# A change to a kernel

A Trainium2 kernel in Tile. Each change is traced through the code before it is run; then its result is given, and at the end why.

## The inputs

From the reference program:

~~~python
D_MODEL = 1024
BATCH = 1
SEQ = 256
DEPTH = 1
N_MIXERS = 2
N_ATTN_LAYERS = (DEPTH + N_MIXERS - 1) // N_MIXERS
N_FOURIER_LAYERS = DEPTH // N_MIXERS
N_DIFF_HEADS = 8
DIFF_HEAD_DIM = D_MODEL // N_DIFF_HEADS // 2
DIFF_V_DIM = 2 * DIFF_HEAD_DIM
Q_BLOCK = 128
N_FOURIER_GROUPS = 4
FOURIER_GROUP_DIM = D_MODEL // N_FOURIER_GROUPS
N_EXPERT_GROUPS = 4
EXPERTS_PER_GROUP = 4
N_EXPERTS = N_EXPERT_GROUPS * EXPERTS_PER_GROUP
EXPERT_TOP_K = 2
D_EXPERT = D_MODEL // 2
N_ADA = 6
ADA_INIT_SCALE = 0.5
EPS = 1e-6
N_ATTN_HEADS = 8
ATTN_HEAD_DIM = 64
KV_LATENT = 256
N_IDX_HEADS = 8
IDX_HEAD_DIM = 32
TOPK_MAX = 256
N_RWKV_HEADS = 8
RWKV_HEAD_DIM = 64
DECAY_LORA = 64
AAA_LORA = 64
GATE_LORA = 160
N_GROUPS = 4
EXPERTS_PER_GROUP_2 = 8
N_EXPERTS_2 = N_GROUPS * EXPERTS_PER_GROUP_2
D_EXPERT_2 = 512
TOP_K_EXPERTS = 2
NORM_EPS = 1e-6
GN_EPS = 64e-5
ATTN_W = N_ATTN_HEADS * ATTN_HEAD_DIM
RWKV_W = N_RWKV_HEADS * RWKV_HEAD_DIM
IDX_Q_W = N_IDX_HEADS * IDX_HEAD_DIM
def setup_inputs(seed=0):
    out = dict(first_inputs(seed))
    for name, value in second_inputs(seed + 1).items():
        if name != "x":
            out[name + "_2"] = value
    return out
def setup_inputs(seed=0):
    import zlib
    import numpy as np
    out = dict(_drawn_inputs(seed))
    spreads = {}
    factors = {'norm_mix': 6.666,
     'norm_ffn': 4.158,
     'attn_lam_q1': 3.155,
     'attn_lam_k1': 102.712,
     'attn_lam_q2': 6.639,
     'attn_lam_k2': 8.0,
     'attn_subln': 4.716,
     'router_group_b': 8.0,
     'router_expert_b': 7.964,
     'mix_norm_g_2': 4.313,
     'kv_norm_g_2': 28.621,
     'q_norm_g_2': 30.375,
     'k_norm_g_2': 32.938,
     'rwkv_w2_2': 5.41,
     'rwkv_a0_2': 7.459,
     'rwkv_k_k_2': 200.0,
     'rwkv_k_a_2': 8.0,
     'rwkv_ln_w_2': 200.0,
     'rwkv_ln_b_2': 197.439,
     'moe_norm_g_2': 14.388,
     'router_expert_bias_2': 32.474,
     'rwkv_w0_2': 2.686}
    for name, (base, spread) in spreads.items():
        noise = np.random.default_rng([zlib.crc32(name.encode()), seed]).standard_normal(out[name].shape)
        drawn = base * np.exp(spread * noise) if base else spread * noise
        out[name] = __import__('jax').numpy.asarray(drawn.astype(out[name].dtype))
    for name, factor in factors.items():
        out[name] = (out[name] * factor).astype(out[name].dtype)
    return out
~~~

## The kernel

This version passes the check below. Parts that the changes do not touch are left out, as marked.

~~~python
import contextlib
import math
import concourse.bass as bass
import concourse.tile as tile
from concourse import mybir
from concourse.masks import make_identity
F32 = mybir.dt.float32
F32R = mybir.dt.float32r
I32 = mybir.dt.int32
AF = mybir.ActivationFunctionType
ALU = mybir.AluOpType
AX = mybir.AxisListType
PSUM = bass.MemoryType.PSUM
P = 128
D = 1024
S = 256
# ... lines 17 to 23 stand in the diff
def fl(ap):
    return ap.rearrange("p a s -> p (a s)")
PLAN = ("m idx kv l qa0 k0 qa1 k1 r0 r1 v0 v1 ga0 ga1 ga2 ga3 gr0 gr1 gr2 gr3 wba0 wba1 wbr0 wbr1 wob0 "
        "wob1 wob2 wob3")
class Ctx:
    pass
class Units:
    def __init__(self, pool, n):
# ... lines 32 to 40 left out
    def get(self, dt=F32):
        t = self.raw()
        v = t.rearrange("p (k s) -> p k s", s=S)
        return (v if dt == F32 else v.bitcast(dt)), t
class Halves:
# ... lines 46 to 48 left out
    def get(self, s=S):
        if not self.list:
            t = self.units.raw()
            self.list += [(t, 0), (t, 1)]
        t, i = self.list.pop(0)
        v = t[:, 1024 * i:1024 * i + 1024].rearrange("p (k s) -> p k s", s=s)
        self.names[id(v)] = t, i, v
        return v
    def free(self, *vs):
        for v in vs:
            t, i, _ = self.names.pop(id(v))
            for e in self.list:
                if e[0] is t:
                    self.list.remove(e)
                    self.units.give(t)
                    break
            else:
                self.list.append((t, i))
    def close(self):
        assert not self.names and not self.list
class Stream:
# ... lines 70 to 72 left out
    def size(self, n, newest=False):
        while len(self.slots) > n:
            self.units.give(self.slots.pop(-1 if newest else 0))
        self.slots[:0] = [self.units.raw() for _ in range(n - len(self.slots))]
    def grow(self):
        self.slots += [self.units.raw() for _ in range(len(self.units.list))]
# ... lines 79 to 81 left out
    def get(self, name):
        return self.asked.pop(name) if name in self.asked else self.load(name)
    def load(self, name):
        src, k = self.items.pop(name)
        t = self.slots.pop(0)
        self.slots.append(t)
        v = t[:, :src.shape[1]]
        self.nc.sync.dma_start(v, src)
        return v.rearrange("p (k n) -> p k n", k=k)
def run(gen):
    for _ in gen:
        pass
def weave(*gens, fill=None, ratio=0.0, waits=0.0):
    live = [[0.0, i, g, w] for i, (g, w) in enumerate(gens)]
# ... lines 96 to 119 left out
def setup(c, tp):
    nc, cp = c.nc, c.const
    V, G = nc.vector, nc.gpsimd
    c.ident = cp.tile([P, P], F32, name="ident")
    make_identity(nc, c.ident)
    c.ones = cp.tile([P, P], F32, name="ones")
    V.memset(c.ones, 1.0)
    c.c32 = cp.tile([P, 1], F32, name="c32")
    V.memset(c.c32, 1.0 / 32)
    c.o32 = cp.tile([P, P], F32, name="o32")
    V.memset(c.o32, 1.0 / 32)
    c.iota = cp.tile([P, P], F32, name="iota")
    c.iota32 = cp.tile([P, P], F32, name="iota32")
# ... lines 133 to 137 left out
    c.sel = cp.tile([P, 2, 32], F32, name="sel")
    for a in range(2):
        V.tensor_tensor(c.sel[:, a], c.ident[:, 64 * a:64 * a + 32], c.ident[:, 64 * a + 32:64 * a + 64], ALU.add)
    c.tri = cp.tile([P, P], F32, name="tri")
    G.memset(c.tri, 1.0)
    G.affine_select(out=c.tri, in_=c.tri, pattern=[[1, P]], compare_op=ALU.is_gt,
                    fill=0.0, base=0, channel_multiplier=-1)
    c.rev = cp.tile([P, 32], F32, name="rev")
    ri = tp.tile([P, 32], I32, name="rev_i")
    G.iota(ri, pattern=[[-1, 32]], base=64, channel_multiplier=0)
    V.tensor_copy(c.rev, ri)
    di = tp.tile([P, 2, S], I32, name="di")
    G.iota(di, pattern=[[P, 2], [-1, S]], base=0, channel_multiplier=1)
    c.negD = cp.tile([P, 2, S], F32, name="negD")
    V.tensor_copy(c.negD, di)
    V.scalar_tensor_tensor(out=c.negD, in0=c.negD, scalar=-1.0, in1=c.negD, op0=ALU.mult, op1=ALU.min)
# ... lines 154 to 157 left out
def load_late(c, tp):
    nc, cp, I = c.nc, c.const, c.I
    lm = tp.tile([P, 4, 64], F32, name="lm")
    for i, nm in enumerate(["attn_lam_q1", "attn_lam_q2", "attn_lam_k1", "attn_lam_k2"]):
# ... lines 162 to 165 left out
    nc.vector.tensor_reduce(ls, lp, AX.X, ALU.add)
    nc.scalar.activation(ls, ls, AF.Exp)
    c.lam = cp.tile([P, 1], F32, name="lam")
# ... lines 169 to 171 left out
    c.subg = cp.tile([P, 1], F32, name="subg")
    nc.vector.tensor_scalar(c.subg, c.col["subln"], 1.0 - lam_init, None, ALU.mult)
def late_pools(c):
    c.const2 = c.stack.enter_context(c.tc.tile_pool(name="const2", bufs=1))
def load_router1(c):
    nc, cp, I = c.nc, c.const2, c.I
    c.rw1 = cp.tile([P, KD, 20], F32, name="rw1")
    nc.scalar.dma_start(c.rw1.rearrange("p k n -> p (k n)"), I["router1"])
    c.rb1 = cp.tile([P, 20], F32, name="rb1")
    nc.scalar.dma_start(c.rb1, I["router1_b"].partition_broadcast(P))
def masks2(c):
    nc, I = c.nc, c.I
    V, G = nc.vector, nc.gpsimd
# ... lines 185 to 196 left out
    nf = c.col["norm_final"].unsqueeze(2).to_broadcast([P, KD, 16])
    V.tensor_tensor(c.nfw[:, :, 16:32], nf, nf, ALU.mult)
    c.nfsel, ni = c.unf[:, 256:258], c.unf[:, 258:259].bitcast(I32)
    G.iota(ni, pattern=[[0, 1]], base=0, channel_multiplier=1)
# ... lines 201 to 203 left out
    c.zr = [new(2, P) for _ in range(3)]
# ... lines 205 to 213 left out
    i4 = c.ident.rearrange("p (g m) -> p g m", g=4)
    for h in range(2):
        V.tensor_copy(c.hb2[:, :, h], i4[:, :, h:h + 1].to_broadcast([P, 4, 64]))
    c.mlt = new(2, 64)
    G.memset(c.mlt, 1.0)
    for h in range(2):
        for i, op in ((0, ALU.is_gt), (1, ALU.is_ge)):
            G.affine_select(out=c.mlt[H2[h], i], in_=c.mlt[H2[h], i], pattern=[[1, 64]], compare_op=op,
                            fill=0.0, base=0, channel_multiplier=-1)
    c.lev = new(6, 64)
    pi, ti, a, b = (fl(c.zr[0])[:, 64 * i:64 * i + 64].bitcast(I32) for i in range(4))
    G.iota(pi, pattern=[[0, 64]], base=0, channel_multiplier=1)
    G.iota(ti, pattern=[[1, 64]], base=0, channel_multiplier=0)
    V.tensor_scalar(pi, pi, 63, None, ALU.bitwise_and)
    def level(dst, si, ti, l):
        V.tensor_scalar(a, si, l, 1, ALU.logical_shift_right, ALU.bitwise_or)
        V.tensor_scalar(b, ti, l, None, ALU.logical_shift_right)
        V.tensor_tensor(dst, a, b, ALU.is_equal)
        V.tensor_scalar(a, si, l, None, ALU.logical_shift_right)
        V.tensor_tensor(a, a, b, ALU.is_equal)
        V.tensor_tensor(dst, dst, a, ALU.subtract)
        V.tensor_scalar(dst, dst, 0.0, None, ALU.max)
    for l in range(6):
        level(c.lev[:, l], ti, pi, l)
    c.nlev = new(2, 64)
    V.tensor_scalar(c.nlev[:, 0], c.lev[:, 0], -1.0, None, ALU.mult)
# ... lines 240 to 243 left out
    c.eye = c.const2.tile([P, 64], F32, name="eye")
    V.tensor_tensor(c.eye, c.ident[:, 0:64], c.ident[:, 64:128], ALU.add)
# ... lines 246 to 249 left out
    for r in range(4):
        G.tensor_copy(c.rep[32:64, 32 * r:32 * r + 32], c.ident[32:64, 32:64])
    c.cm = new(2, S)
    G.memset(c.cm, 0.0)
    G.affine_select(out=c.cm, in_=c.cm, pattern=[[P, 2], [-1, S]], compare_op=ALU.is_ge,
                    fill=NEG, base=0, channel_multiplier=1)
# ... lines 256 to 262 left out
def setup2(c):
    nc, cp, I = c.nc, c.const2, c.I
    V, G = nc.vector, nc.gpsimd
# ... lines 266 to 304 left out
    ps = bank(c)
# ... lines 306 to 309 left out
    row = c.small.tile([P, 512], F32, name="mvsum", bufs=1)
# ... lines 311 to 315 left out
        row = matvec_rows(c, cond, [c.st.get(nm + "a"), c.st.get(nm + "b")])
# ... lines 317 to 326 left out
    V = nc.vector
# ... lines 328 to 333 left out
    for (_, f), eng in zip(jobs, engs):
# ... lines 335 to 377 left out
        ps = bank(c)
        for i, row in enumerate(rows):
# ... lines 380 to 389 left out
    V = c.nc.vector
    V.tensor_scalar(y.bitcast(I32), v.bitcast(I32), -0.5, float(0x5f3759df), ALU.mult, ALU.add)
    for _ in range(3):
        V.tensor_tensor(z, y, y, ALU.mult)
        V.scalar_tensor_tensor(out=z, in0=z, scalar=-0.5, in1=v, op0=ALU.mult, op1=ALU.mult)
        V.scalar_tensor_tensor(out=y, in0=z, scalar=1.5, in1=y, op0=ALU.add, op1=ALU.mult)
def token_sum(c, sq, kn, pool, w=None, sel=None):
    nc = c.nc
    ps = bank(c)
# ... lines 399 to 421 left out
    ps = bank(c)
# ... lines 423 to 439 left out
def modulated(c, src, rs, A, B, pool, out=None, hi=None, lo=None, ks=range(KD), each=None):
# ... lines 441 to 463 left out
        self.c, self.plan, self.free = c, plan, free
        self.tiles, self.users = {}, {}
# ... lines 466 to 485 left out
    def get(self, name):
        assert self.plan[self.taken][0] == name, (name, self.plan[self.taken])
        self.taken += 1
        self.prepare(self.taken - self.done)
        w = self.tiles.pop(name)
        self.prepare(1)
        return w
# ... lines 493 to 499 left out
        if any(f is u for f in self.free):
# ... lines 501 to 508 left out
def fm3(c, ps, w, c0, n, x, kn=KD):
# ... lines 510 to 514 left out
def fm3g(c, ps, w, c0, n, x, kn=KD):
# ... lines 516 to 521 left out
def fm(c, ps, w, c0, n, x, kn=KD):
# ... lines 523 to 526 left out
    V, A, T = nc.vector, nc.scalar, nc.tensor
    yield -2.0
    ps = bank(c)
# ... lines 530 to 558 left out
    V, A = c.nc.vector, c.nc.scalar
# ... lines 560 to 567 left out
    T = c.nc.tensor
    ps = [pool.tile([P, 512], F32, name=f"e{i}") for i in range(6)]
# ... lines 570 to 586 left out
def attention1(c, x, o, qkv, ap, sps, pop):
    nc, st = c.nc, c.st
    V, A, G, T = nc.vector, nc.scalar, nc.gpsimd, nc.tensor
# ... lines 590 to 653 left out
    def norm(po, al):
        ss = ap.tile([P, 4], F32, name="oss", bufs=2)
        on = ap.tile([P, 4, P], F32, name="on", bufs=2)
        p4 = po.rearrange("p t j d -> p (t j) d")
# ... lines 658 to 669 left out
        A.activation(oh, pt, AF.Copy, scale=c.subg)
        V.scalar_tensor_tensor(out=ol, in0=pt, scalar=c.subg, in1=oh.bitcast(F32), op0=ALU.mult, op1=ALU.subtract)
# ... lines 672 to 699 left out
        self.c, self.x, self.name, self.ps = c, x, name, ps
# ... lines 701 to 737 left out
        c, T = self.c, self.c.nc.tensor
# ... lines 739 to 755 left out
        c, V = self.c, self.c.nc.vector
# ... lines 757 to 780 left out
    ps = bank(c)
# ... lines 782 to 787 left out
        self.c, self.ps, self.rb, self.G, self.E, self.first, self.cap = c, ps, rb, G, E, first, cap
        self.pool = pool
        self.NE = NE = G * E
        T = self.T
# ... lines 792 to 801 left out
        V = self.c.nc.vector
# ... lines 803 to 810 left out
        c, nc, T, G, E, NE = self.c, self.c.nc, self.T, self.G, self.E, self.NE
        V = nc.vector
# ... lines 813 to 831 left out
        A = self.A = T([P, 2, NE], "A")
# ... lines 833 to 845 left out
        nc, T = self.c.nc, self.T
# ... lines 847 to 853 left out
        c, nc, NE, A = self.c, self.c.nc, self.NE, self.A
# ... lines 855 to 865 left out
        nc, T, NE, gs = self.c.nc, self.T, self.NE, self.gs
        V = nc.vector
# ... lines 868 to 877 left out
def dispatch(c, ep, tok, slot, e0, n, cap, xe, low=None):
# ... lines 879 to 887 left out
    per = 512 // m
    nb = KD // per
    for b0 in range(0, nb, 4):
        bs = [(kp, bank(c)) for kp in range(b0, min(b0 + 4, nb))]
        for i, h in enumerate(tok):
            for kp, ps in bs:
# ... lines 894 to 898 left out
                for jj in range(per) if i else ():
                    k = per * kp + jj
                    o, src = xe[:, k], ps[:, jj * m:(jj + 1) * m]
# ... lines 902 to 906 left out
def hidden(c, ep, pg, cap):
# ... lines 908 to 917 left out
    p4 = pt[:, :4 * w].rearrange("p (f a s) -> p f a s", f=4, a=2)
# ... lines 919 to 939 left out
def gated(c, ep, py, gc, gt, qs=(0, 1)):
# ... lines 941 to 967 left out
def load_gain(c, ap, pool):
    gt = pool.tile([P, 512], F32, name="gt")
    for q in range(2):
        c.nc.scalar.dma_start(gt[H2[q]], ap[5 * D + 512 * q:5 * D + 512 * (q + 1)].partition_broadcast(64))
    return gt
def to_features(c, acc):
    def add(yy, PT, stop=False, qs=(0, 1)):
        for q in qs:
            for b in range(4):
                fb = 4 * q + b
                c.nc.tensor.matmul(acc[:, fb // 2, (fb % 2) * S:(fb % 2 + 1) * S], yy[:, q, b * P:(b + 1) * P], PT,
                                   start=False, stop=stop, skip_group_check=True)
    return add
def to_rows(c, acc):
    def add(yy, PT, stop=False, qs=(0, 1)):
        for q in qs:
            for t in range(2):
                c.nc.tensor.matmul(acc[:, 2 * t + q], PT[:, t * P:(t + 1) * P], yy[:, q],
                                   start=False, stop=stop, skip_group_check=True)
    return add
def experts(c, pfx, NE, tok, slot, gate, add, cap, ep, gt, at={}, end=lambda q: None):
# ... lines 989 to 994 left out
        py = bank(c)
# ... lines 996 to 1020 left out
        w, py = st.get(f"{pfx}d{e}q{q}"), bank(c)
# ... lines 1022 to 1055 left out
def block1(c, xT):
    nc, tc, st, I = c.nc, c.tc, c.st, c.I
# ... lines 1058 to 1060 left out
    def mv(*parts, hs=(0, 1)):
        for i in parts:
            for h in hs:
                o = slice(8 * i + 4 * h, 8 * i + 4 * h + 4)
# ... lines 1065 to 1070 left out
    his = [un.raw() for _ in range(6)]
    c.sp = Splits(c, [(f"win{w}{q}{h}", "vg") for h in "ab" for w in range(3) for q in range(2)],
                  [(u[:, :1024], u[:, 1024:]) for u in his])
    with tc.tile_pool(name="n1", bufs=1) as np_, tc.tile_pool(name="pe1", bufs=1, space=PSUM) as pe1:
# ... lines 1075 to 1080 left out
        def ready(h):
            o = slice(4 * h, 4 * h + 4)
# ... lines 1083 to 1096 left out
    sums = [usum[:, 512 * i:512 * i + 512] for i in range(4)]
# ... lines 1098 to 1104 left out
    with tc.tile_pool(name="px1", bufs=1, space=PSUM) as px:
        c.banks.append((pl, 1))
        with tc.tile_pool(name="at", bufs=1) as ap, tc.tile_pool(name="sps", bufs=3, space=PSUM) as sps:
# ... lines 1108 to 1111 left out
            proj, heads, done = attention1(c, x, (oh, ol), qkv, ap, sps, banks(c, px, 1, "po"))
# ... lines 1113 to 1118 left out
            def dense():
# ... lines 1120 to 1122 left out
                c.sp.free.append((uxh, uxl))
                c.sp.prepare(1)
                st.ahead([n for n, _ in c.sp.plan if n in st.items])
# ... lines 1126 to 1143 left out
    un.give(*(t for u in c.sp.free for t in u))
    th, tl = (t.rearrange("p (t d) -> p t d", t=2).bitcast(F32R) for t in (uoh, uol))
    with contextlib.ExitStack() as stack:
# ... lines 1147 to 1157 left out
        for b in range(4):
            nc.tensor.matmul(acc[:, b], c.ident, fl(xT[:, 2 * b:2 * b + 2]), start=True, stop=False, skip_group_check=True)
        split_rows(c)
        st.grow()
        add = to_features(c, acc)
# ... lines 1163 to 1174 left out
    ps = bank(c)
    for j in range(2):
        yield from fm3g(c, ps[:, j * S:(j + 1) * S], w, j * P, P, x)
    c.sp.release(name)
    sink(ps)
def shifted(c, ps, out, mu, omu):
    c.nc.scalar.activation(out, ps, AF.Identity, scale=omu)
    c.nc.vector.scalar_tensor_tensor(out=out[:, 1:], in0=ps[:, :S - 1], scalar=mu, in1=out[:, 1:],
# ... lines 1183 to 1188 stand in the diff
        self.gl = rp.tile([P, 2, S], F32, name="gl")
    def mixed(self, x, kw):
        c, gl, col = self.c, self.gl, self.c.col
        w = c.sp.get("m")
        pm = bank(c)
        fm3(c, pm[:, :S], w, 0, P, x)
        c.sp.release("m")
# ... lines 1196 to 1198 left out
    def lora(self, x):
        c, rp, col, sl = self.c, self.rp, self.c.col, self.sl
        V, A, G, T = c.nc.vector, c.nc.scalar, c.nc.gpsimd, c.nc.tensor
# ... lines 1202 to 1209 left out
        for dst, r, b in ((lw, H2[0], col["hw0"]), (th, H2[1], col["ha0"])):
            for bp in range(2):
# ... lines 1212 to 1215 left out
                for j in range(2):
                    A.activation(dst[:, 2 * bp + j], ps[:, j * S:(j + 1) * S], AF.Tanh,
                                 bias=b[:, 2 * bp + j:2 * bp + j + 1], scale=0.5)
                yield 0.9
        sl.free(los)
# ... lines 1221 to 1223 left out
        rst = fl(c.reset)
        for b in range(4):
            V.tensor_tensor_scan(cs[:, b], rst, lw[:, b], 0.0, ALU.mult, ALU.add)
        sl.free(lw)
        self.ec, self.en = sl.get(), sl.get()
        A.activation(self.ec, cs, AF.Exp)
        A.activation(self.en, cs, AF.Exp, scale=-1.0)
        sl.free(cs)
        self.dec = rp.tile([P, 16], F32, name="dec")
        V.tensor_copy(self.dec, chunks(self.ec)[:, :, 63])
# ... lines 1234 to 1237 left out
    def project(self, x, early):
        c, rp, col, sl = self.c, self.rp, self.c.col, self.sl
        V, A, G, T = c.nc.vector, c.nc.scalar, c.nc.gpsimd, c.nc.tensor
        def lin(nm, dst, m0):
            for q in range(2):
                def sink(ps):
                    for j in range(2):
                        b = 2 * q + j
                        shifted(c, ps[:, j * S:(j + 1) * S], dst[:, b], col["mu"][:, m0 + b:m0 + b + 1],
# ... lines 1247 to 1256 left out
        sl.free(sq)
        kk, th = sl.get(), self.th
        for i in range(2):
            ps = bank(c)
            for j in range(2):
                T.matmul(ps[:, j * S:(j + 1) * S], fl(c.hb2[:, 2 * i + j]), y, start=True, stop=True)
# ... lines 1263 to 1271 left out
        sl.free(kf)
# ... lines 1273 to 1275 left out
        kkr = self.kkr = self.ukkr.rearrange("p (i a s) -> p i a s", i=16, a=2)
        V.tensor_tensor(kkr[:, :, 0, 1:64], chunks(kk)[:, :, 1:64], chunks(ec)[:, :, 0:63], ALU.mult)
        V.tensor_copy(kkr[:, :, 0, 0:1], chunks(kk)[:, :, 0:1])
        V.tensor_tensor(kkr[:, :, 1], chunks(r), chunks(ec), ALU.mult)
        sl.free(ec)
        bt, kt = sl.get(), sl.get()
        G.tensor_tensor(bt, kk, th, ALU.mult)
        sl.free(kk, th)
        V.tensor_tensor(kt, k, en, ALU.mult)
        V.tensor_tensor(bt, bt, en, ALU.mult)
        sl.free(en)
        self.bt, self.kt = bt, kt
# ... lines 1288 to 1294 left out
        for bp in range(2):
            ps = bank(c)
            T.matmul(ps, c.blk, fl(r[:, 2 * bp:2 * bp + 2]), start=True, stop=True)
            V.tensor_tensor(fl(bon[:, 2 * bp:2 * bp + 2]), ps, fl(v[:, 2 * bp:2 * bp + 2]), ALU.mult)
            yield 0.9
        sl.free(r, k)
        for b in range(4):
            G.tensor_scalar(bon[:, b], bon[:, b], col["ln_b"][:, b:b + 1], None, ALU.add)
    def products(self, pb):
        c, sl = self.c, self.sl
# ... lines 1305 to 1311 stand in the diff
        bc = lambda m, n: m.unsqueeze(1).to_broadcast([P, n, 64])
        half = lambda: pb().rearrange("p (c s) -> p c s", s=64)
# ... lines 1314 to 1341 stand in the diff
            for i in range(8):
                for r_ in H2:
                    T.matmul(ps[r_, i], kkr[r_, o.start + i, 0], chunks(self.bt)[r_, o.start + i], start=True, stop=True)
                if i == 3:
                    yield 1.1 / 2
            V.tensor_tensor(X[:, o], ps, bc(c.nlev[:, 0], 8), ALU.mult)
            V.tensor_tensor(X[:, o], X[:, o], bc(c.eye, 8), ALU.add)
# ... lines 1349 to 1365 stand in the diff
                    for r_ in H2:
                        T.matmul(ps[r_, i], self.akT[r_, o.start + i], self.vt[r_, o.start + i], start=True, stop=True)
                    if i == 3:
# ... lines 1369 to 1387 stand in the diff
                    for r_ in H2:
                        T.matmul(pt[r_, i], Pm[r_, o.start + i], XT[r_, o.start + i], start=True, stop=True)
                    if i == 3:
                        yield 1.1 / 2
# ... lines 1392 to 1409 stand in the diff
        vt, ktt, bb, R, XT = self.vt, self.ktt, self.bb, self.R, self.XT
        half = lambda: pb().rearrange("p (c s) -> p c s", s=64)
        quarter = lambda: pb().rearrange("p (c a s) -> p c a s", c=4, a=2)
        os = [slice(0, 8), slice(8, 16)]
        UG, MQ = R, kkr
        for hp in range(4):
            ps = quarter()
            for ci in range(4):
                for r_ in H2:
                    T.matmul(fl(ps[r_, ci]), XT[r_, 4 * hp + ci], fl(R[r_, 4 * hp + ci]), start=True, stop=True)
                if ci == 1:
                    yield 0.9 / 2
            A.activation(UG[:, 4 * hp:4 * hp + 4], ps, AF.Copy, scale=-1.0)
# ... lines 1423 to 1454 stand in the diff
            for hp in range(4):
                for r_ in H2:
                    T.matmul(ps[r_, hp], MQ[r_, 4 * hp + ci, 0], N[r_, 4 * hp + ci - 1], start=True, stop=True)
            V.tensor_tensor(N4[:, :, ci], N4[:, :, ci], ps[:, 0:4], ALU.add)
            yield 0.65
# ... lines 1460 to 1478 stand in the diff
        c, rp, col, yT, sl = self.c, self.rp, self.c.col, self.yT, self.sl
        V, A, G, T = c.nc.vector, c.nc.scalar, c.nc.gpsimd, c.nc.tensor
        sq = sl.get()
        for bp in range(2):
            ps = bank(c)
            y2 = fl(yT[:, 2 * bp:2 * bp + 2])
            T.matmul(ps, c.blk, y2, start=True, stop=True)
# ... lines 1486 to 1490 left out
        for bp in range(2):
# ... lines 1492 to 1497 left out
            A.copy(fl(g[:, 2 * bp:2 * bp + 2]), ps)
# ... lines 1499 to 1501 left out
        for i in range(2):
            ps = bank(c)
            for j in range(2):
                T.matmul(ps[:, j * S:(j + 1) * S], fl(c.hb2[:, 2 * i + j]), y, start=True, stop=True)
            y2 = fl(yT[:, 2 * i:2 * i + 2])
# ... lines 1507 to 1513 left out
        sl.free(sq, g, self.bon)
def take(gen, n):
    for _ in range(n):
        try:
            yield next(gen)
        except StopIteration:
            return
class Dsa:
    def __init__(self, c, sl, rp):
        self.c, self.sl, self.rp = c, sl, rp
# ... lines 1524 to 1526 left out
    def index(self, x):
        c, sl, rp, kw = self.c, self.sl, self.rp, self.kw
        V, A, G, T = c.nc.vector, c.nc.scalar, c.nc.gpsimd, c.nc.tensor
        qi, ki = self.idx[:, 0:2], self.idx[:, 2]
        yield from lin_block(c, "idx", x, lambda ps: A.copy(fl(qi), ps))
        ps = bank(c)
        T.matmul(ps[:, :S], c.rep[32:64], kw[32:64], start=True, stop=True)
        A.copy(ki, ps[:, :S])
        pw = bank(c)
        for t in range(2):
            T.transpose(pw[:, t * 8:t * 8 + 8], kw[64:72, t * P:(t + 1) * P], c.ident[64:72, 64:72])
        wi = rp.tile([P, 2, 8], F32, name="wi")
        V.tensor_scalar(fl(wi), pw[:, 0:16], 32 ** -0.5 * 8 ** -0.5, None, ALU.mult)
        self.wi = wi
        yield 0.5
    def topk(self):
        c, sl, rp = self.c, self.sl, self.rp
        V, A, G, T = c.nc.vector, c.nc.scalar, c.nc.gpsimd, c.nc.tensor
# ... lines 1545 to 1547 left out
        for t in range(2):
            n = (t + 1) * P
            sc, wk = fl(scs[:, 0:4])[:, t * P:t * P + n], fl(pens)[:, t * P:t * P + n]
            for hp in range(4):
                ps = bank(c)
                for j in range(2):
                    rr = slice(32 * hp, 32 * hp + 32)
                    T.matmul(ps[:, j * n:(j + 1) * n], qi[rr, j, t * P:(t + 1) * P], ki[rr, :n],
                             start=True, stop=True)
                rl = rls[:, 2 * (hp % 2):2 * (hp % 2) + 2]
                A.activation(rl[:, :, :n], ps[:, :2 * n].rearrange("p (j s) -> p j s", j=2), AF.Relu)
                for j in range(2):
                    h = hp + 4 * j
# ... lines 1561 to 1571 left out
        sl.free(rls, self.idx)
        self.scs, self.picked = scs, True
    def head_norm(self, x, g, n):
        c, sl, rp = self.c, self.sl, self.rp
        V, A, G, T = c.nc.vector, c.nc.scalar, c.nc.gpsimd, c.nc.tensor
# ... lines 1577 to 1581 left out
        sl.free(sq)
        yield -1.0
        for i in range(2):
            ps = bank(c)
            for j in range(2):
                T.matmul(ps[:, j * S:(j + 1) * S], fl(c.hb2[:, 2 * i + j]), y, start=True, stop=True)
# ... lines 1588 to 1592 left out
    def qkv(self, x):
        c, sl, rp = self.c, self.sl, self.rp
        V, A, G, T = c.nc.vector, c.nc.scalar, c.nc.gpsimd, c.nc.tensor
        kvs = sl.get()
        kv, sq = kvs[:, 0:2], kvs[:, 2:4]
        yield from lin_block(c, "kv", x, lambda ps: V.tensor_copy(fl(kv), ps))
# ... lines 1599 to 1603 left out
        for q in range(2):
            yield from lin_block(c, f"qa{q}", x, lambda ps: A.copy(fl(qT[:, 2 * q:2 * q + 2]), ps))
# ... lines 1606 to 1617 left out
        for bp in range(2):
# ... lines 1619 to 1621 left out
            A.copy(fl(kT[:, 2 * bp:2 * bp + 2]), ps)
# ... lines 1623 to 1629 left out
        sl.free(kvs)
        own.size(0)
        yield from self.head_norm(kT, c.col["kg"], 1)
    def heads(self, pb):
        c, sl, rp = self.c, self.sl, self.rp
        V, A, G, T = c.nc.vector, c.nc.scalar, c.nc.gpsimd, c.nc.tensor
# ... lines 1636 to 1639 left out
        three = [sl.get(512) for _ in range(2)]
        pen = fl(self.pens)
        def scores(h):
            rr, hp = H2[h % 2], h // 2
            ps = pb()
            sc = three[0][:, h % 2]
            mx = rp.tile([P, 4], F32, name="dmx", bufs=2)
            for t in range(2):
                n = (t + 1) * P
                o = slice(t * P, t * P + n)
                T.matmul(ps[:, o], qT[rr, hp, t * P:(t + 1) * P], kT[rr, hp, :n], start=True, stop=True)
                V.tensor_tensor_reduce(out=sc[:, o], in0=ps[:, o], in1=pen[:, o], scale=-2.0 ** -(h + 1), scalar=3.0e38,
                                       op0=ALU.add, op1=ALU.min, accum_out=mx[:, t:t + 1])
            for t in range(2):
                o = slice(t * P, t * P + (t + 1) * P)
                A.activation(sc[:, o], sc[:, o], AF.Exp, bias=mx[:, t:t + 1], scale=-1.0, accum_out=mx[:, 2 + t:3 + t])
            V.reciprocal(mx[:, 2:4], mx[:, 2:4])
            for t in range(2):
                o = slice(t * P, t * P + (t + 1) * P)
                G.tensor_scalar(sc[:, o], sc[:, o], mx[:, 2 + t:3 + t], None, ALU.mult)
            return sc
        def rest(h, sc):
            rr, hp = H2[h % 2], h // 2
            pt = pb()
            for s in range(3):
                T.transpose(pt[:, s * P:(s + 1) * P], sc[:, s * P:(s + 1) * P], c.ident)
            pT = three[1][:, h % 2]
            A.copy(pT[:, :3 * P], pt[:, :3 * P])
            yield 0.33
            yield -1.17
            po = pb()
# ... lines 1671 to 1674 left out
            V.tensor_copy(oT[rr, hp], po[rr, :S])
# ... lines 1676 to 1685 left out
        sl.free(self.scs, qT, kT, v, *three)
# ... lines 1687 to 1694 left out
def block2(c, acc, out):
    nc, tc, st, I = c.nc, c.tc, c.st, c.I
    V, A, G, T = nc.vector, nc.scalar, nc.gpsimd, nc.tensor
# ... lines 1698 to 1700 left out
    (xh, uxh), (xl, uxl) = (un.get(F32R) for _ in range(2))
# ... lines 1702 to 1707 left out
    with tc.tile_pool(name="n2", bufs=1) as np_:
# ... lines 1709 to 1718 left out
        V.scalar_tensor_tensor(out=v[:, :, 1], in0=v[:, :, 0], scalar=EPS, in1=v[:, :, 1], op0=ALU.mult, op1=ALU.add)
# ... lines 1720 to 1729 left out
    with tc.tile_pool(name="hp2", bufs=1) as hp, tc.tile_pool(name="rp", bufs=1) as rp:
        c.sp.free += [(hp.tile([P, 2048], F32, name=f"hi{i}"), un.raw()) for i in range(2)]
        sl = Halves(un)
# ... lines 1733 to 1743 left out
        def branch(br, of):
            while br not in ready:
                yield -0.3
            src = of()
# ... lines 1748 to 1753 left out
            for q in range(2):
# ... lines 1755 to 1757 left out
                for fp in range(2):
# ... lines 1759 to 1762 left out
                    t2 = fl(th[br][:, b:b + 2])
                    V.scalar_tensor_tensor(out=t2, in0=t2, scalar=1.0, in1=ps, op0=ALU.add, op1=ALU.mult)
                    if br == "r":
                        o = slice(b, b + 2)
# ... lines 1767 to 1795 left out
        with tc.tile_pool(name="pj", bufs=2, space=PSUM) as pj, tc.tile_pool(name="pb", bufs=1, space=PSUM) as pbp:
# ... lines 1797 to 1828 left out
        un.give(*(l for _, l in c.sp.free))
    th_, tl_ = (t.rearrange("p (t d) -> p t d", t=2).bitcast(F32R) for t in (uxh, uxl))
    with stack:
# ... lines 1832 to 1843 left out
        add = to_rows(c, acc)
# ... lines 1845 to 1847 left out
        def end(q):
            for t, (copy, dma) in enumerate(((V.tensor_copy, nc.sync), (A.copy, nc.scalar))):
                f = c.xe[:, 512 * (2 * q + t):512 * (2 * q + t + 1)]
                copy(f, acc[:, 2 * t + q])
# ... lines 1852 to 1854 left out
def tiles():
    it = {}
    a = slice(None)
# ... lines 1858 to 1860 left out
    def cols(name, key, x0, n):
        for q in range(n):
            w(f"{name}{q}", key, (a, slice(x0 + 256 * q, x0 + 256 * q + 256)))
    for b, x in (("a", ""), ("b", "_2")):
        for i in range(12):
            cs = slice(512 * i, 512 * (i + 1))
            if b == "a" or i < 4:
                for h in range(2):
                    w(f"ad{b}{i}{'ab'[h]}", f"ada_w{x}", (slice(512 * h, 512 * (h + 1)), cs), k=4)
            else:
                for h in range(4):
                    w(f"ad{b}{i}{h}", f"ada_w{x}", (slice(256 * h, 256 * (h + 1)), cs), k=2)
    for p in range(3):
        for q in range(4):
            cs = slice(D * p + 256 * q, D * p + 256 * (q + 1))
            for h in range(2) if q < 2 else ():
                w(f"win{p}{q}{'ab'[h]}", "attn_w_in", (slice(512 * h, 512 * (h + 1)), cs), k=4)
# ... lines 1878 to 1881 left out
    w("m", i, (a, slice(2856, 2888)), (a, slice(1024, 1120)))
    w("l", i, (a, slice(2600, 2856)))
    w("idx", i, (a, slice(768, 1024)))
    w("kv", i, (a, slice(512, 768)))
# ... lines 1886 to 1891 left out
    for q in range(2):
        cs = slice(512 * q, 512 * (q + 1))
# ... lines 1894 to 1896 left out
    for pfx, n, x in (("x", 16, ""), ("y", 32, "_2")):
        for e in range(n):
            for h in range(2):
                hs = slice(512 * h, 512 * (h + 1))
                w(f"{pfx}g{e}{h}", f"expert_w_gate{x}", (e, hs), k=4)
                w(f"{pfx}u{e}{h}", f"expert_w_up{x}", (e, hs), k=4)
                w(f"{pfx}d{e}{h}", f"expert_w_down{x}", (e, slice(256 * h, 256 * (h + 1))), k=2)
        for q in range(2):
            w(f"{pfx}d{n - 1}q{q}", f"expert_w_down{x}", (n - 1, a, slice(512 * q, 512 * (q + 1))), k=4)
# ... lines 1906 to 1915 left out
def columns(vec):
    return sum(n for _, n in vec)
# ... lines 1918 to 1927 left out
    one = {n: np.asarray(a) for n, a in inputs.items() if a.size}
    one = {n: a if n == "norm_final" else a[0] for n, a in one.items()}
# ... lines 1930 to 1948 left out
    for key, at, k in tiles().values():
# ... lines 1950 to 1954 left out
    for name, (key, at, k) in tiles().items():
# ... lines 1956 to 1962 left out
def width(key, at):
    s = at[-1]
    if isinstance(s, slice) and s.start is not None and (len(at) == 3 or not key.startswith("expert")):
        return s.stop - s.start
    return {"w_kv_up_2": 1024}.get(key, 1024 if "down" in key else 512)
def build(tc, I, out):
    c = Ctx()
    nc = tc.nc
    c.tc, c.nc, c.I = tc, nc, I
    with tc.tile_pool(name="const", bufs=1) as c.const, \
            tc.tile_pool(name="units", bufs=1) as upool, \
            tc.tile_pool(name="small", bufs=2) as c.small, \
            tc.tile_pool(name="ps", bufs=2, space=PSUM) as c.ps, contextlib.ExitStack() as c.stack:
        c.banks = [(c.ps, 2)]
        c.turn = 0
        c.un = Units(upool, NU)
        c.st = Stream(nc, weights(I), c.un)
        xT, c.uxT = c.un.get()
        c.st.size(7)
        with tc.tile_pool(name="ld", bufs=1) as lp:
            nc.sync.dma_start(c.uxT, I["x"])
            load_vectors(c)
            setup(c, lp)
        acc = block1(c, xT)
        block2(c, acc, out)
# ... lines 1988 to 1994 stand in the diff
        aps[name] = nc.dram_tensor("in_" + name, a.shape, mybir.dt.from_np(a.dtype), kind="ExternalInput").ap()
    out = nc.dram_tensor("out_0", (1, S, D), F32, kind="ExternalOutput").ap()
    with tile.TileContext(nc) as tc:
        build(tc, aps, out)
    r = run_bass_kernel_spmd(nc, [arrays], core_ids=[0])
    return r.results[0]["out_0"]
~~~

## The check

Each version is built for the chip and then run in the instruction-level simulator with its race detector on. The run must end, and the outputs must be finite and agree with the reference within bounds. A version can fail by a data race, a semaphore race, a deadlock, NaN or inf, wrong values, a read of memory that it has not written, or a refusal by the build. The simulator fills memory that was never written with NaN and refuses most reads of bytes that still belong to an earlier tile. Tile gives a tile its slot at its first write; tiles of one tag take their slots in the order in which the code first writes them, while other ready work may be reordered; a deadlock over slots is found when the kernel is built. The race detector takes semaphore waits and drains, with what follows from them, as order. Queue order serves between TensorE's matmuls and transposes, except in the row-tile case below; on another engine it does not order a compute instruction's write after an earlier compute instruction's read, whatever the distance. It also counts as data races, when nothing orders them, two engines on one PSUM bank and 32-partition quadrant, reads included; two matmuls from different row tiles of one tiling mode into one bank and quadrant; and two Pool instructions in which different Q7 cores both read or both write the same 16 partitions, the cores being counted from each operand's start partition. A wait on an engine's compute instruction covers its earlier compute instructions. Most reads of SBUF or PSUM bytes last written under another tensor's name are refused, padding included.

## Change 1, to the kernel above

~~~diff
--- before.py
+++ after.py
@@ -17,7 +17,7 @@
 KD = D // P
 EPS = 1e-6
 NEG = -1.0e30
-NU = 21
+NU = 22
 H2 = [slice(0, 64), slice(64, 128)]
 def kpn(ap):
     return ap.rearrange("(k p) n -> p k n", p=P)
@@ -1183,6 +1183,8 @@
                                      op0=ALU.mult, op1=ALU.add)
 def chunks(t):
     return t.rearrange("p b (c s) -> p (b c) s", s=64)
+def quads(y):
+    return [(2 * y + c, h, 2 * y + h) for c in range(2) for h in range(2)]
 class Rwkv:
     def __init__(self, c, sl, rp):
         self.c, self.sl, self.rp = c, sl, rp
@@ -1305,7 +1307,7 @@
         V, A, G, T = c.nc.vector, c.nc.scalar, c.nc.gpsimd, c.nc.tensor
         kkr = self.kkr
         two = lambda t: t.rearrange("p (i a s) -> p i a s", i=16, a=2)
-        abT, X, XT, Pm = (sl.get(64) for _ in range(4))
+        abT, abX, X, XT, Pm = (sl.get(64) for _ in range(5))
         self.ubb = c.un.raw()
         self.XT, bb = XT, two(self.ubb)
         self.bb = bb
@@ -1314,28 +1316,23 @@
         os = [slice(0, 8), slice(8, 16)]
         def prod(src, o1, o2):
             lhs = chunks(src)
-            for hp in range(4):
-                ps = pb()
-                p4 = ps.rearrange("p (c a s) -> p c a s", c=4, a=2)
-                for ci in range(4):
-                    i = 4 * hp + ci
-                    for r_ in H2:
-                        T.matmul(fl(p4[r_, ci]), lhs[r_, i], fl(kkr[r_, i]), start=True, stop=True)
-                    if ci == 1:
-                        yield 0.9 / 2
-                for o, a in ((o1, 0), (o2, 1)):
-                    V.tensor_tensor(o[:, 4 * hp:4 * hp + 4], p4[:, :, a], bc(c.mlt[:, a], 4), ALU.mult)
-                yield 0.9 / 2
-        def tokens(src, dst, cp):
+            for x in (0, 8):
+                ps = [pb().rearrange("p (c a s) -> p c a s", c=4, a=2) for _ in H2]
+                for y in range(4):
+                    for i, h, j in quads(x // 2 + y):
+                        T.matmul(fl(ps[h][H2[i % 2], y]), lhs[H2[h], i], fl(kkr[H2[h], i]), start=True, stop=True)
+                    yield 0.3
+                for h in range(2):
+                    for o, a in ((o1, 0), (o2, 1)):
+                        V.tensor_tensor(o[:, x + h:x + 8:2], ps[h][:, :, a], bc(c.mlt[:, a], 4), ALU.mult)
+        def turned(src, dst, cp):
             for o in os:
                 ps = half()
-                for i in range(8):
-                    for r_ in H2:
-                        T.matmul(ps[r_, i], src[r_, o.start + i], c.ident[r_, r_], start=True, stop=True)
-                    if i == 3:
-                        yield 1.1 / 2
+                for i in range(0, 8, 2):
+                    T.transpose(fl(ps[:, i:i + 2]), src[:, o.start + i:o.start + i + 2], c.ident)
+                    if i % 4:
+                        yield 0.3
                 cp(dst[:, o], ps)
-                yield 1.1 / 2
         yield from prod(self.bt, abT, bb[:, :, 1])
         for o in os:
             ps = half()
@@ -1349,17 +1346,26 @@
             G.tensor_tensor(XT[:, o], abT[:, o], bc(c.nlev[:, 1], 8), ALU.mult)
             G.tensor_tensor(XT[:, o], XT[:, o], bc(c.eye, 8), ALU.add)
             yield 1.1 / 2
+        for o in os:
+            ps = half()
+            for i in range(8):
+                for r_ in H2:
+                    T.matmul(ps[r_, i], chunks(self.bt)[r_, o.start + i], kkr[r_, o.start + i, 0], start=True, stop=True)
+                if i == 3:
+                    yield 1.1 / 2
+            A.copy(abX[:, o], ps)
+            yield 1.1 / 2
+        sl.free(abT)
         def others():
-            yield from tokens(chunks(self.bt), bb[:, :, 0], A.copy)
+            yield from turned(chunks(self.bt), bb[:, :, 0], A.copy)
             sl.free(self.bt)
             vt, ktt = self.vt, self.ktt = chunks(self.v), chunks(self.kt)
-            yield from tokens(vt, vt, A.copy)
+            yield from turned(vt, vt, A.copy)
             self.akT, self.bkT = sl.get(64), sl.get(64)
             yield from prod(self.kt, self.akT, self.bkT)
-            yield from tokens(ktt, ktt, A.copy)
+            yield from turned(ktt, ktt, A.copy)
             self.uR = c.un.raw()
             self.R = two(self.uR)
-            yield from tokens(kkr[:, :, 0], self.R[:, :, 1], A.copy)
             for o in os:
                 ps = half()
                 for i in range(8):
@@ -1369,19 +1375,20 @@
                         yield 1.1 / 2
                 A.copy(self.R[:, o, 0], ps)
                 yield 1.1 / 2
+            A.copy(self.akT, kkr[:, :, 0])
+            yield from turned(self.akT, self.R[:, :, 1], A.copy)
             sl.free(self.akT)
         side = others()
         for l in range(1, 6):
-            for o in os:
-                ps = half()
-                for i in range(8):
-                    for r_ in H2:
-                        T.matmul(ps[r_, i], abT[r_, o.start + i], X[r_, o.start + i], start=True, stop=True)
-                    if i == 3:
-                        yield 1.1 / 2
-                V.tensor_tensor(Pm[:, o], ps, bc(c.lev[:, l], 8), ALU.mult)
-                yield 1.1 / 2
-                yield from take(side, 2)
+            ps = half(), half()
+            for y in range(8):
+                for i, h, j in quads(y):
+                    T.matmul(ps[h][H2[i % 2], y], abX[H2[h], i], X[H2[h], i], start=True, stop=True)
+                if y % 2:
+                    yield 0.35
+            for h in range(2):
+                V.tensor_tensor(Pm[:, h::2], ps[h], bc(c.lev[:, l], 8), ALU.mult)
+            yield from take(side, 4)
             for o in os:
                 pt = half()
                 for i in range(8):
@@ -1392,18 +1399,12 @@
                 yield 1.1 / 2
                 V.tensor_tensor(XT[:, o], XT[:, o], pt, ALU.subtract)
                 yield from take(side, 2)
-            for o in os if l < 5 else ():
-                px = half()
-                for i in range(8):
-                    for r_ in H2:
-                        T.matmul(px[r_, i], XT[r_, o.start + i], c.ident[r_, r_], start=True, stop=True)
-                    if i == 3:
-                        yield 1.1 / 2
-                A.copy(X[:, o], px)
-                yield 1.1 / 2
-                yield from take(side, 2)
+            if l < 5:
+                for _ in turned(XT, X, A.copy):
+                    yield 0.3
+                    yield from take(side, 1)
         yield from side
-        sl.free(abT, X, Pm)
+        sl.free(abX, X, Pm)
     def chunk_chain(self, pb):
         c, rp, kkr, sl = self.c, self.rp, self.kkr, self.sl
         V, A, G, T = c.nc.vector, c.nc.scalar, c.nc.gpsimd, c.nc.tensor
@@ -1423,32 +1424,33 @@
             yield 0.9 / 2
         sl.free(XT)
         N = sl.get(64)
-        for hp in range(4):
-            ps = quarter()
-            for ci in range(4):
-                i = 4 * hp + ci
-                for r_ in H2:
-                    T.matmul(fl(ps[r_, ci]), UG[r_, i, 1], fl(bb[r_, i]), start=True, stop=True)
-                if ci == 1:
-                    yield 0.9 / 2
-            o = slice(4 * hp, 4 * hp + 4)
-            V.tensor_tensor(MQ[:, o, 0], ps[:, :, 0], c.eye.unsqueeze(1).to_broadcast([P, 4, 64]), ALU.add)
-            V.tensor_tensor(MQ[:, o, 1], ps[:, :, 1], kkr[:, o, 1], ALU.add)
-            o1 = slice(4 * hp + 1, 4 * hp + 4)
-            G.tensor_tensor(MQ[:, o1], MQ[:, o1],
-                            self.dec[:, 4 * hp:4 * hp + 3].unsqueeze(2).unsqueeze(3).to_broadcast([P, 3, 2, 64]), ALU.mult)
-            yield 0.9 / 2
-        for o in os:
-            ps = half()
-            for i in range(8):
-                k = o.start + i
-                for r_ in H2:
-                    T.matmul(ps[r_, i], ktt[r_, k], vt[r_, k], start=True, stop=False)
-                    T.matmul(ps[r_, i], bb[r_, k, 0], UG[r_, k, 0], start=False, stop=True)
-                if i == 3:
-                    yield 3.0 / 2
-            A.copy(N[:, o], ps)
-            yield 3.0 / 2
+        for x in (0, 8):
+            ps = quarter(), quarter()
+            for y in range(4):
+                for i, h, j in quads(x // 2 + y):
+                    r_ = H2[i % 2]
+                    T.matmul(fl(ps[i % 2][H2[h], y]), UG[r_, j, 1], fl(bb[r_, j]), start=True, stop=True)
+                yield 0.3
+            for a in range(2):
+                o = slice(x + a, x + 8, 2)
+                V.tensor_tensor(MQ[:, o, 0], ps[a][:, :, 0], c.eye.unsqueeze(1).to_broadcast([P, 4, 64]), ALU.add)
+                V.tensor_tensor(MQ[:, o, 1], ps[a][:, :, 1], kkr[:, o, 1], ALU.add)
+            for i in (x, x + 4):
+                G.tensor_tensor(MQ[:, i + 1:i + 4], MQ[:, i + 1:i + 4],
+                                self.dec[:, i:i + 3].unsqueeze(2).unsqueeze(3).to_broadcast([P, 3, 2, 64]), ALU.mult)
+        def two_sums(pairs):
+            ps = half(), half()
+            for z, (a, b) in enumerate(pairs):
+                for y in range(8):
+                    for i, h, j in quads(y):
+                        T.matmul(ps[i % 2][H2[h], y], a[H2[i % 2], j], b[H2[i % 2], j], start=z + y == 0, stop=z == 1,
+                                 skip_group_check=True)
+                    if y % 2:
+                        yield 0.4
+            return ps
+        ps = yield from two_sums([(ktt, vt), (bb[:, :, 0], UG[:, :, 0])])
+        for a in range(2):
+            A.copy(N[:, a::2], ps[a])
         N4 = N.rearrange("p (h c) s -> p h c s", c=4)
         for ci in (1, 2):
             ps = half()
@@ -1460,19 +1462,19 @@
             yield -0.85
         yT = self.yT = sl.get()
         yc = chunks(yT)
+        ps = yield from two_sums([(vt, self.bkT), (UG[:, :, 0], bb[:, :, 1])])
+        for a in range(2):
+            V.tensor_copy(yc[:, a::2], ps[a])
         for o in os:
             ps = half()
             for i in range(8):
-                k = o.start + i
-                for r_ in H2:
-                    T.matmul(ps[r_, i], vt[r_, k], self.bkT[r_, k], start=True, stop=False)
-                    T.matmul(ps[r_, i], UG[r_, k, 0], bb[r_, k, 1], start=False, stop=k % 4 == 0)
-                    if k % 4:
-                        T.matmul(ps[r_, i], N[r_, k - 1], MQ[r_, k, 1], start=False, stop=True)
-                if i == 3:
-                    yield 3.9 / 2
-            V.tensor_copy(yc[:, o], ps)
-            yield 3.9 / 2
+                for r_ in H2 if i % 4 else ():
+                    T.matmul(ps[r_, i], N[r_, o.start + i - 1], MQ[r_, o.start + i, 1], start=True, stop=True)
+                if i % 4 == 3:
+                    yield 0.4
+            for x in (1, 5):
+                y3 = yc[:, o.start + x:o.start + x + 3]
+                V.tensor_tensor(y3, y3, ps[:, x:x + 3], ALU.add)
         sl.free(self.v, self.kt, self.bkT, N)
         c.un.give(self.uR, self.ubb, self.ukkr)
     def finish(self):
@@ -1988,7 +1990,7 @@
 def kernel(**inputs):
     import concourse.bacc as bacc
     from concourse.bass_utils import run_bass_kernel_spmd
-    nc = bacc.Bacc("TRN2", target_bir_lowering=False, num_devices=1)
+    nc = bacc.Bacc("TRN2", target_bir_lowering=False, num_devices=1, dynamic_dma_scratch_size=4096)
     arrays, aps = {}, {}
     for name, a in lay_out(inputs).items():
         arrays["in_" + name] = a
~~~

### Trace

1. The hunks, in order:
   - `NU` goes from 21 to 22, one more unit tile.
   - `quads(y)` is a new index helper.
   - `products` takes a fifth half, `abX`. `prod` uses two PSUM tiles at once. `tokens` becomes `turned`, which uses full transposes.
   - A new loop fills `abX`, and `abT` is freed early.
   - `others` calls `turned`, and copies `kkr[:, :, 0]` into `akT`.
   - The level loop reads `abX`, fills two banks, and ends with `turned(XT, X)`.
   - `chunk_chain` forms `MQ` by `quads`; `N` and `yT` come from `two_sums`, with one start per bank half, and the `N` term of `yT` is added afterwards.
   - `Bacc` receives `dynamic_dma_scratch_size=4096`.

2. Space. `Units` views are `[P, 8, 256]` fp32, which is 8 KiB a partition, so `NU` adds 8192 bytes. The Trainium skill (SBUF) gives 224 KiB less 16 KiB of SWDGE descriptor scratch. If the argument sets that scratch per partition, 12288 bytes come back and the net is 4096 bytes freed. Every printed DMA is issued from `nc.sync` or `nc.scalar`, and the skill's DMA page says HWDGE has no SBUF descriptor ring. Whether an omitted line issues a DMA from Pool cannot be seen. No refusal follows from printed lines.

3. `quads` by hand. `quads(0)` is (0,0,0), (0,1,1), (1,0,0), (1,1,1) as (i, h, j). `quads(7)` has i = 14, 15 and j = 14, 15. Call "plain" the layout with (head half h, chunk i) at partitions `H2[h]`, index i. Call "swapped" the layout with the same block at partitions `H2[i % 2]`, index j = 2y + h.

4. `prod`. For x = 8, y = 3, `quads(7)` writes `ps[h][H2[i % 2], 3]` from `lhs[H2[h], i]` and `kkr[H2[h], i]`. The evacuation `o[:, x + h:x + 8:2]` puts column y at x + 2y + h, which is j. So `abT`, `bb[:, :, 1]`, `akT` and `bkT` become swapped. All four y and both partition halves are written before the read. `mlt` is the same on both halves, since the setup loops over `H2[h]`. Could two row tiles meet in a bank? The row tile is h and the bank is `ps[h]`; each bank sees one row tile, and its two column tiles use different quadrants. No conflict.

5. `turned`. The input `src[:, i:i + 2]` is 128 partitions by 128 elements, and the output is `fl(ps[:, i:i + 2])`. Block (partition half c, index i + a) lands at (half a, index i + c), transposed, so plain becomes swapped and swapped becomes plain. The four transposes (i = 0, 2, 4, 6) fill 512 columns, one bank. In place, `turned(vt, vt)` reads half `o` completely before `cp(dst[:, o], ps)`. The input is a 3-D view where other transposes here take 2-D ones, but its two inner dims are contiguous for `chunks(...)`, `XT` and `akT`. The strided `kkr[:, :, 0]` is first copied to `akT`, so each input merges to one run. Whether the builder objects to the unmerged shape is not printed.

6. First `X` and `XT`. `X` comes from unchanged matmuls on plain `kkr` and `bt`, so it is plain. `XT` comes from `abT` and is swapped. `abX` is `bt` against `kkr[..., 0]` at `H2`, so it is plain, but it carries no `mlt` mask. Does the missing mask change values? At level l, `X` is block diagonal in blocks of 2^l. `lev[:, l]` keeps rows of an odd block against columns of the even one before it. For those rows every s with nonzero `X[s, t]` lies in the even block, so s < row and the strict mask would be 1 there. Elsewhere `X` is exactly zero or the product is masked off. The unmasked entries were also formed in PSUM by the old `prod`, before its mask, so this adds no new magnitude. The values agree.

7. Level loop. `abX[H2[h], i]` and `X[H2[h], i]` are both plain. The output is `ps[h][H2[i % 2], y]`, y = 0..7, 64 columns each, one bank. `Pm[:, h::2]` is swapped. `pt` uses `Pm[r_, k]` and `XT[r_, k]`, both swapped, and `XT` stays swapped. `turned(XT, X, A.copy)` returns `X` to plain for the next level; at l = 5 it is skipped and `X` is not read again. `XT` is complete before each turn by Tile's tracked dependence.

8. `others`. `bt` is turned to `bb[:, :, 0]`, then freed; the `abX` loop that reads it precedes. `prod(self.kt, ...)` runs before `turned(ktt, ktt)`, so it still sees plain `kt`. `R[:, o, 0]` multiplies swapped `akT` and `vt` slot by slot. Only then does `A.copy(self.akT, kkr[:, :, 0])` overwrite `akT`, with equal shapes `[P, 16, 64]`. `R[:, :, 1]` becomes swapped. `kkr[:, :, 0]` is not replaced until `MQ` in `chunk_chain`.

9. PSUM slots. A pair is obtained by consecutive `pb()` calls, and the first `quads` writes both tiles before any yield. `side` can pause with a pair open while the main path asks for two more. Could that be a cycle? A main tile waiting for a slot waits on the side's remaining matmuls, which need only data already produced, and ready work may be issued around the wait. The pair itself needs two different slots; the body of `pb` is left out, so two slots are not proved.

10. Halves. At entry there are five `get(64)` instead of four, at most one more unit, and `NU` supplies one. `sl.free(abT)` precedes `others`, which takes `akT` and `bkT`; from there the live count is the old one. At the end `abX, X, Pm` are freed, and `XT` in `chunk_chain`, so `close` still balances. The omitted stream sizes prevent a full count.

11. `MQ`. `UG` inherits the swapped layout from `XT` and `R`. The matmul reads (`H2[i % 2]`, j) and writes `ps[i % 2][H2[h], y]`. With x = 8, y = 3, i = 15, h = 1: bank 1, upper half, read at j = 15, stored at `MQ[:, 9:16:2]` position 3, index 15. Plain, and matching `kkr[:, o, 1]`. The `dec` factors use i = x and x + 4, chunks 1..3 of each group of four, as before. Each bank again has one row tile.

12. `two_sums`. `start` is true for z = 0, y = 0, on four matmuls: bank 0 lower, bank 0 upper, bank 1 lower, bank 1 upper. The Trainium skill (PSUM) says such a matmul clears the written-bits of the whole 2 KiB bank in the quadrants written. So each bank half is cleared once; y = 1..7 at z = 0 overwrite, and z = 1 adds. The dangerous case, a second start between the two sums of one column, does not occur. MATMULs complete in program order by the same page, and the operands of y = 0 become ready no later than the rest.

13. Sums and `yT`. The outputs `N[:, a::2]` and `yc[:, a::2]` are plain. The `N` recurrence and the last term read plain `N` and `MQ`. Columns 0 and 4 of the last `ps` are unwritten; the additions read `ps[:, 1:4]` and `ps[:, 5:8]` only. Each addition has a single PSUM input. `o.start` is 0 or 8, so `i % 4` equals the old `k % 4`.

14. Weighing. No printed line gives a fault. The residual risks are the unseen body of `pb`, the 3-D transpose input and the unit count. The riskiest new access is the accumulation in a shared bank in `two_sums`, closed by `start=z + y == 0` with one row tile per bank. The forecast is that it passes.

Verdict before the run: it passes the check (chance of passing: 79 in 100).

### Result

The version passed the check. It also gave the right result on a Trainium2 chip.

## Why change 1 passed

A near version failed with a data race:

~~~text
PsumBankConflict: PSUM bank conflict (core 0): PE WRITE(b_4903) and the earlier PE WRITE(b_4903) both use PSUM bank 4, partitions 0-31, and nothing orders them: the earlier instruction is PE instruction #2512 and engine PE is only synchronized with PE instructions through #2461. PSUM collision: two Tensor Engine matmuls from different row tiles (stationary operands at SBUF partitions 0 and 64, tiling mode 64x64) write the same PSUM bank quadrant (partitions 0-63 and 0-63) without ordering. The PE array runs different row tiles of one tiling mode concurrently; on trn2 this is NRT error 1004 (PSUM_COLLISION) at 4 or more fp32 columns per matmul and silently wrong sums at 1-2 columns.
[cut]
~~~

From that version to this one:

~~~diff
--- before.py
+++ after.py
@@ -1184,6 +1184,6 @@
 def chunks(t):
     return t.rearrange("p b (c s) -> p (b c) s", s=64)
-def quads(hp, c2):
-    return [(4 * hp + 2 * c2 + c, h, 4 * hp + 2 * c2 + h) for c in range(2) for h in range(2)]
+def quads(y):
+    return [(2 * y + c, h, 2 * y + h) for c in range(2) for h in range(2)]
 class Rwkv:
     def __init__(self, c, sl, rp):
@@ -1317,13 +1317,13 @@
         def prod(src, o1, o2):
             lhs = chunks(src)
-            for hp in range(4):
-                ps = pb()
-                p4 = ps.rearrange("p (c a s) -> p c a s", c=4, a=2)
-                for c2 in range(2):
-                    for i, h, j in quads(hp, c2):
-                        T.matmul(fl(p4[H2[i % 2], j % 4]), lhs[H2[h], i], fl(kkr[H2[h], i]), start=True, stop=True)
+            for x in (0, 8):
+                ps = [pb().rearrange("p (c a s) -> p c a s", c=4, a=2) for _ in H2]
+                for y in range(4):
+                    for i, h, j in quads(x // 2 + y):
+                        T.matmul(fl(ps[h][H2[i % 2], y]), lhs[H2[h], i], fl(kkr[H2[h], i]), start=True, stop=True)
                     yield 0.3
-                for o, a in ((o1, 0), (o2, 1)):
-                    V.tensor_tensor(o[:, 4 * hp:4 * hp + 4], p4[:, :, a], bc(c.mlt[:, a], 4), ALU.mult)
+                for h in range(2):
+                    for o, a in ((o1, 0), (o2, 1)):
+                        V.tensor_tensor(o[:, x + h:x + 8:2], ps[h][:, :, a], bc(c.mlt[:, a], 4), ALU.mult)
         def turned(src, dst, cp):
             for o in os:
@@ -1381,13 +1381,13 @@
         side = others()
         for l in range(1, 6):
-            for o in os:
-                ps = half()
-                for hp in (o.start // 4, o.start // 4 + 1):
-                    for c2 in range(2):
-                        for i, h, j in quads(hp, c2):
-                            T.matmul(ps[H2[i % 2], j - o.start], abX[H2[h], i], X[H2[h], i], start=True, stop=True)
+            ps = half(), half()
+            for y in range(8):
+                for i, h, j in quads(y):
+                    T.matmul(ps[h][H2[i % 2], y], abX[H2[h], i], X[H2[h], i], start=True, stop=True)
+                if y % 2:
                     yield 0.35
-                V.tensor_tensor(Pm[:, o], ps, bc(c.lev[:, l], 8), ALU.mult)
-                yield from take(side, 2)
+            for h in range(2):
+                V.tensor_tensor(Pm[:, h::2], ps[h], bc(c.lev[:, l], 8), ALU.mult)
+            yield from take(side, 4)
             for o in os:
                 pt = half()
@@ -1425,27 +1425,31 @@
         sl.free(XT)
         N = sl.get(64)
-        for hp in range(4):
-            ps = quarter()
-            for c2 in range(2):
-                for i, h, j in quads(hp, c2):
+        for x in (0, 8):
+            ps = quarter(), quarter()
+            for y in range(4):
+                for i, h, j in quads(x // 2 + y):
                     r_ = H2[i % 2]
-                    T.matmul(fl(ps[H2[h], i % 4]), UG[r_, j, 1], fl(bb[r_, j]), start=True, stop=True)
+                    T.matmul(fl(ps[i % 2][H2[h], y]), UG[r_, j, 1], fl(bb[r_, j]), start=True, stop=True)
                 yield 0.3
-            o = slice(4 * hp, 4 * hp + 4)
-            V.tensor_tensor(MQ[:, o, 0], ps[:, :, 0], c.eye.unsqueeze(1).to_broadcast([P, 4, 64]), ALU.add)
-            V.tensor_tensor(MQ[:, o, 1], ps[:, :, 1], kkr[:, o, 1], ALU.add)
-            o1 = slice(4 * hp + 1, 4 * hp + 4)
-            G.tensor_tensor(MQ[:, o1], MQ[:, o1],
-                            self.dec[:, 4 * hp:4 * hp + 3].unsqueeze(2).unsqueeze(3).to_broadcast([P, 3, 2, 64]), ALU.mult)
-        for o in os:
-            ps = half()
-            q4 = [quads(hp, c2) for hp in (o.start // 4, o.start // 4 + 1) for c2 in range(2)]
-            for z, (a, b) in enumerate(((ktt, vt), (bb[:, :, 0], UG[:, :, 0]))):
-                for q in q4:
-                    for i, h, j in q:
-                        T.matmul(ps[H2[h], i - o.start], a[H2[i % 2], j], b[H2[i % 2], j], start=z == 0, stop=z == 1,
+            for a in range(2):
+                o = slice(x + a, x + 8, 2)
+                V.tensor_tensor(MQ[:, o, 0], ps[a][:, :, 0], c.eye.unsqueeze(1).to_broadcast([P, 4, 64]), ALU.add)
+                V.tensor_tensor(MQ[:, o, 1], ps[a][:, :, 1], kkr[:, o, 1], ALU.add)
+            for i in (x, x + 4):
+                G.tensor_tensor(MQ[:, i + 1:i + 4], MQ[:, i + 1:i + 4],
+                                self.dec[:, i:i + 3].unsqueeze(2).unsqueeze(3).to_broadcast([P, 3, 2, 64]), ALU.mult)
+        def two_sums(pairs):
+            ps = half(), half()
+            for z, (a, b) in enumerate(pairs):
+                for y in range(8):
+                    for i, h, j in quads(y):
+                        T.matmul(ps[i % 2][H2[h], y], a[H2[i % 2], j], b[H2[i % 2], j], start=z + y == 0, stop=z == 1,
                                  skip_group_check=True)
-                    yield 0.2
-            A.copy(N[:, o], ps)
+                    if y % 2:
+                        yield 0.4
+            return ps
+        ps = yield from two_sums([(ktt, vt), (bb[:, :, 0], UG[:, :, 0])])
+        for a in range(2):
+            A.copy(N[:, a::2], ps[a])
         N4 = N.rearrange("p (h c) s -> p h c s", c=4)
         for ci in (1, 2):
@@ -1459,19 +1463,17 @@
         yT = self.yT = sl.get()
         yc = chunks(yT)
+        ps = yield from two_sums([(vt, self.bkT), (UG[:, :, 0], bb[:, :, 1])])
+        for a in range(2):
+            V.tensor_copy(yc[:, a::2], ps[a])
         for o in os:
             ps = half()
-            q4 = [quads(hp, c2) for hp in (o.start // 4, o.start // 4 + 1) for c2 in range(2)]
-            for z, (a, b) in enumerate(((vt, self.bkT), (UG[:, :, 0], bb[:, :, 1]))):
-                for q in q4:
-                    for i, h, j in q:
-                        T.matmul(ps[H2[h], i - o.start], a[H2[i % 2], j], b[H2[i % 2], j], start=z == 0,
-                                 stop=z == 1 and i % 4 == 0, skip_group_check=True)
-                    yield 0.2
-            for i in range(o.start, o.stop):
+            for i in range(8):
                 for r_ in H2 if i % 4 else ():
-                    T.matmul(ps[r_, i - o.start], N[r_, i - 1], MQ[r_, i, 1], start=False, stop=True, skip_group_check=True)
+                    T.matmul(ps[r_, i], N[r_, o.start + i - 1], MQ[r_, o.start + i, 1], start=True, stop=True)
                 if i % 4 == 3:
                     yield 0.4
-            V.tensor_copy(yc[:, o], ps)
+            for x in (1, 5):
+                y3 = yc[:, o.start + x:o.start + x + 3]
+                V.tensor_tensor(y3, y3, ps[:, x:x + 3], ALU.add)
         sl.free(self.v, self.kt, self.bkT, N)
         c.un.give(self.uR, self.ubb, self.ukkr)
~~~

The riskiest point is that head half and chunk change places in `quads`, so matmuls whose operands start at partitions 0 and 64 write the same 64 output partitions. The message and the Trainium skill (PSUM) give the rule: different row tiles of one tiling mode may not write one bank and quadrant at the same time; queue order does not separate them.

The near version did that. `T.matmul(fl(p4[H2[i % 2], j % 4]), lhs[H2[h], i], ...)` sends (0,0,0) and (0,1,1) to partitions 0-63 of one `ps`, from row tiles 0 and 64. The message names exactly those tiles and both `0-63` ranges. Its pair is likely this `prod`, but the level, `MQ`, `N` and `yT` loops had the same form.

Here `ps[h][H2[i % 2], y]` gives each row tile its own bank, and where the row is `H2[i % 2]` the bank is `ps[i % 2]`. The last `yT` term, whose row and column halves are both `r_`, has its own `ps` and is added by `V.tensor_tensor`.

`start=z + y == 0` holds the sums. By the skill page, the near version's `start=z == 0` on every column would clear earlier columns' written-bits, so the second sum would overwrite most of the first (inferred; the message shown reports only the race).

The trace in hindsight. The forecast was right. Steps 4, 11 and 12 decided it: one row tile per bank, and one start per bank half before the second sum adds. Step 6's "no new magnitude" covers only the entries of `abX` themselves: their products with `X` that `lev` then masks off are new in PSUM, and only the pass shows them harmless. Step 9 rested on the left-out body of `pb` and on a guess that ready work passes a slot wait; step 10 on unseen stream sizes; step 2 on the meaning of the scratch argument; step 12 on the order in which operands become ready. The pass settles, for the build and the simulator, the space, the slots, the 3-D transpose input, and the dropped mask on `abX` within the bounds; the stated chip result settles that the chip ran it correctly.

To carry over. When matmul output halves are rearranged so that the output partitions no longer follow the operand partitions, list row tile, bank and quadrant for each matmul and give each row tile its own bank. When several accumulated columns share a bank, check that no later start in that quadrant falls between a column's first and second sum.
